# A change to a kernel

A Trainium2 kernel in Tile. Each change is traced through the code before it is run; then its result is given, and at the end why.

## The inputs

From the reference program:

~~~python
D_MODEL = 1024
BATCH = 1
SEQ = 1024
DEPTH = 1
MIX_WIDTH = D_MODEL
ATTN_WIDTH = MIX_WIDTH // 2
POOL_WIDTH = MIX_WIDTH - ATTN_WIDTH
HEAD_DIM = 64
N_HEADS = ATTN_WIDTH // HEAD_DIM
POOL_WINDOWS = (2, 4, 8, 16)
N_POOL_GROUPS = len(POOL_WINDOWS)
POOL_GROUP = POOL_WIDTH // N_POOL_GROUPS
D_FF = 4 * D_MODEL
PLE_DIM = 256
Q_BLOCK = 128
LN_EPS = 1e-5
RMS_EPS = 1e-6
DN_ALPHA = float((2 * DEPTH) ** 0.25)
DN_BETA = float((8 * DEPTH) ** -0.25)
PROJ_WIDTH = 3 * ATTN_WIDTH + POOL_WIDTH
kernel_name = "hymba_stickbreak_pool_deepnorm"
_first_inputs = setup_inputs
_narrow_inputs = setup_inputs
~~~

The reference program's inputs, by name, type and shape:

~~~text
x: float32 [1, 1024, 1024]
p: float32 [1, 1, 1024, 256]
emb_ln_g: float32 [1024]
emb_ln_b: float32 [1024]
w_in: float32 [1, 1024, 2048]
attn_out_g: float32 [1, 512]
w_pool: float32 [1, 4, 128, 128]
pool_scale: float32 [1, 512]
w_out: float32 [1, 1024, 1024]
ln1_g: float32 [1, 1024]
ln1_b: float32 [1, 1024]
w_up: float32 [1, 1024, 4096]
w_down: float32 [1, 4096, 1024]
ln2_g: float32 [1, 1024]
ln2_b: float32 [1, 1024]
w_ple: float32 [1, 256, 1024]
w_ple_gate: float32 [1, 1024, 1024]
ln3_g: float32 [1, 1024]
ln3_b: float32 [1, 1024]
~~~

## The kernel

This version passes the check below. Parts that the changes do not touch are left out, as marked.

~~~python
from contextlib import ExitStack
import concourse.bass as bass
import concourse.tile as tile
from concourse import mybir
from concourse.masks import make_identity
from concourse._compat import with_exitstack
F32 = mybir.dt.float32
F32R = mybir.dt.float32r
AF = mybir.ActivationFunctionType
ALU = mybir.AluOpType
AX = mybir.AxisListType
PSUM = bass.MemoryType.PSUM
DRAM = bass.MemoryType.DRAM
P = 128
S = 1024
D = 1024
NT = S // P
NK = D // P
CH = 512
NH = 8
HD = 64
FF = 4096
NF = FF // P
WINDOWS = (2, 4, 8, 16)
PAD = 16
ALPHA = float(2 ** 0.25)
LN_EPS = 1e-5
RMS_EPS = 1e-6
@with_exitstack
def hymba_layer(ctx: ExitStack, tc: tile.TileContext, x, p, emb_g, emb_b, w_in, attn_g, w_pool,
                pool_scale, w_out, ln1_g, ln1_b, w_up, w_down, ln2_g, ln2_b, w_ple, w_gate,
                ln3_g, ln3_b, out):
    nc = tc.nc
    V, A, G, T = nc.vector, nc.scalar, nc.gpsimd, nc.tensor
    x, out, p = x[0], out[0], p[0, 0]
    w_in, w_pool, w_out, w_up, w_down = w_in[0], w_pool[0], w_out[0], w_up[0], w_down[0]
    w_ple, w_gate = w_ple[0], w_gate[0]
    const = ctx.enter_context(tc.tile_pool(name="const", bufs=1))
    small = ctx.enter_context(tc.tile_pool(name="small", bufs=4))
    sb = ctx.enter_context(tc.tile_pool(name="sb", bufs=1))
    pspool = ctx.enter_context(tc.tile_pool(name="ps", bufs=1, space=PSUM))
    dram = ctx.enter_context(tc.tile_pool(name="dram", bufs=1, space=DRAM))
    BUFS = {"X": 8, "K": 14, "ra": 6, "at": 4, "VS": 3, "DG": 1, "wr": 2, "wt": 4}
    def slot(tag, name, dt=F32):
        return sb.tile([P, 1024], dt, name=name, tag=tag, bufs=BUFS[tag])
    def big(name):
        return sb.tile([P, 2048], F32R, name=name, tag="X", bufs=BUFS["X"])
    def bank(tag, name="bk"):
        return pspool.tile([P, CH], F32, name=name, tag=tag, bufs=2)
    def split(src, h, l, eng=None):
        A.copy(out=h, in_=src)
        (eng or V).tensor_tensor(out=l, in0=src, in1=h.bitcast(F32), op=ALU.subtract)
    def mm3(ps, lh, ll, rh, rl, start, stop, **kw):
        T.matmul(ps, lhsT=lh, rhs=rh, start=start, stop=False, **kw)
        T.matmul(ps, lhsT=lh, rhs=rl, start=False, stop=False, **kw)
        T.matmul(ps, lhsT=ll, rhs=rh, start=False, stop=stop, **kw)
    def load(dst, src):
        nc.sync.dma_start(out=dst, in_=src)
    def load_split(src, h, l, shape=None, eng=None):
        raw = slot("wr", "wraw")
        load(raw.rearrange(*shape[:1], **shape[1]) if shape else raw, src)
        split(raw, h, l, eng)
    def load_rows(tag, vec, name):
        t = slot(tag, name)
        load(t, vec.unsqueeze(0).broadcast_to([P, D]))
        return t
    def col_block(w, c0):
        h, l = slot("wt", "wh", F32R), slot("wt", "wl", F32R)
        sh = ("p (k c) -> p k c", dict(c=P))
        load_split(w[:, c0:c0 + P].rearrange("(k p) c -> p k c", p=P), h, l, sh)
        return h.rearrange(sh[0], **sh[1]), l.rearrange(sh[0], **sh[1])
    def norm_stats(src, tag="", st=None):
        if st is None:
            st = small.tile([P, 2, 6], F32, name="st", tag="st" + tag)
            for n in range(2):
                V.bn_stats(out=st[:, n, :], in_=src[:, n * CH:(n + 1) * CH])
        mv = small.tile([P, 2], F32, name="mv", tag="mv" + tag)
        V.bn_aggr(out=mv, in_=st)
        var = small.tile([P, 1], F32, name="var", tag="var" + tag)
        V.tensor_scalar_add(out=var, in0=mv[:, 1:2], scalar1=LN_EPS)
        rs = small.tile([P, 1], F32, name="rs", tag="rs" + tag)
        G.tensor_tensor(out=rs, in0=var, in1=mhalf[:, 0:1], op=ALU.pow)
        return mv, rs
    def norm_apply(src, dst, g, b, stats, done=None):
        mv, rs = stats
        parts = [slice(0, CH), slice(CH, D)] if done else [slice(0, D)]
        for cs in parts:
            V.scalar_tensor_tensor(out=dst[:, cs], in0=src[:, cs], scalar=mv[:, 0:1],
                                   in1=g[:, cs], op0=ALU.subtract, op1=ALU.mult)
        for cs in parts:
            V.scalar_tensor_tensor(out=dst[:, cs], in0=dst[:, cs], scalar=rs, in1=b[:, cs],
                                   op0=ALU.mult, op1=ALU.add)
            if done:
                done(cs)
    def layer_norm(src, dst, g, b, tag="", st=None, done=None):
        norm_apply(src, dst, g, b, norm_stats(src, tag, st), done)
    def transposed(src, tags, k0, n):
        tp = bank(tags, "tp")
        for j in range(n):
            T.transpose(tp[:, j * P:(j + 1) * P], src[:, (k0 + j) * P:(k0 + j + 1) * P], ident)
        return tp[:, 0:n * P].rearrange("p (k t) -> p k t", t=P)
    ident = const.tile([P, P], F32, name="ident")
    make_identity(nc, ident)
    mhalf = const.tile([P, 16], F32, name="mhalf")
    V.memset(mhalf, -0.5)
    rc = const.tile([P, 16], F32, name="rc")
    for i in range(16):
        V.memset(rc[:, i:i + 1], 1.0 / (i + 1))
    hm = const.tile([P, 2], F32, name="hm")
# ... lines 110 to 112 left out
    eps = const.tile([P, 1], F32, name="eps")
    V.memset(eps, RMS_EPS)
    osc = const.tile([P, NK], F32, name="osc")
    xspill = dram.tile([NT, P, D], F32, name="xspill")
    xh = [[big("xh").rearrange("p (k t) -> p k t", t=CH) for _ in range(2)] for _ in range(2)]
    xl = [[big("xl").rearrange("p (k t) -> p k t", t=CH) for _ in range(2)] for _ in range(2)]
    def x_ap(parts, k, c):
        return parts[c][k // 4][:, k % 4, :]
    wv, xt, xn = [], {}, {}
    for kk in range(4):
        wv.append((slot("at" if kk < 2 else "ra", "wvh", F32R),
                   slot("at" if kk < 2 else "ra", "wvl", F32R)))
    vspill = dram.tile([NT, P, D], F32, name="vspill")
    mspill = dram.tile([NK, P, S], F32, name="mspill")
    def fetch0(i):
        xt[i] = slot("K", "xt")
        load(xt[i], x[i * P:(i + 1) * P, :])
    def fetch_wv(kk):
        load_split(w_in[kk * 256:(kk + 1) * 256, 1024:1536]
                   .rearrange("(k p) c -> p k c", p=P), *wv[kk],
                   ("p (k c) -> p k c", dict(c=CH)), G if kk else V)
    def norm0(i):
        xn[i] = slot("K", "xn")
        layer_norm(xt[i], xn[i], g0, b0)
        ts = slice(i % 4 * P, (i % 4 + 1) * P)
        for q in range(2):
            tp = transposed(xn[i], "b4", 4 * q, 4)
            split(tp, xh[i // 4][q][:, :, ts], xl[i // 4][q][:, :, ts])
    def values(i):
        ts = slice(i % 4 * P, (i % 4 + 1) * P)
        pv = bank("b0", "pv")
        for k in range(NK):
            wh, wl = wv[k // 2]
            cs = slice(k % 2 * CH, (k % 2 + 1) * CH)
            mm3(pv, x_ap(xh, k, i // 4)[:, ts], x_ap(xl, k, i // 4)[:, ts], wh[:, cs], wl[:, cs],
                k == 0, k == NK - 1)
        vst = slot("ra", "vst", F32R)
        parts = vst.rearrange("p (h w d) -> p h w d", w=2, d=HD)
        split(pv.rearrange("p (h d) -> p h d", d=HD), parts[:, :, 0, :], parts[:, :, 1, :])
        load(vspill[i], vst.bitcast(F32))
    class Stream:
        def __init__(self):
            self.parts, self.names, self.due, self.rate = [], [], 0.0, 0.0
        def add(self, steps, name=None):
            self.parts.append(steps)
            self.names.append(name)
        def run(self, n):
            while n > 0 and self.parts:
                if next(self.parts[0], None) is None:
                    self.parts.pop(0)
                    self.names.pop(0)
                else:
                    n -= 1
        def share(self, amount):
            self.due += amount * self.rate
            self.run(int(self.due))
            self.due -= int(self.due)
        def until(self, name):
            while name in self.names:
                self.run(1)
        def finish(self):
            self.run(1 << 30)
# ... lines 175 to 181 left out
    def fetch(c0):
        if c0 not in loaded:
            loaded[c0] = col_block(w_in, c0)
    def proj_chunk(c0, c, evacuate):
        fetch(c0)
        wh, wl = loaded[c0]
        pq = bank("b0", "pq")
        for k in range(NK):
            mm3(pq, wh[:, k, :], wl[:, k, :], x_ap(xh, k, c), x_ap(xl, k, c),
                k == 0, k == NK - 1)
            if k == 1 and blocks.index(c0) + 1 < len(blocks):
                fetch(blocks[blocks.index(c0) + 1])
            if k == NK - 1:
                evacuate(slice(c * CH, (c + 1) * CH), pq)
            yield True
    def queries_keys(pr):
        t = {}
        def q_out(cs, pq):
            if "qs" not in t:
                t["qs"] = [slot("K", "qs", F32R) for _ in range(2)]
            for j in range(2):
                r, r2, qs = rows[j], rows[1 - j], t["qs"][j]
                A.copy(out=qs[r, cs], in_=pq[r])
                V.tensor_tensor(out=qs[r2, cs], in0=pq[r], in1=qs.bitcast(F32)[r, cs],
                                op=ALU.subtract)
        def k_out(cs, pq):
            if "kl" not in t:
                t["kl"] = [slot("K", "kl", F32R) for _ in range(2)]
                t["kh"] = [slot("K", "kh", F32R) for _ in range(2)]
                for j in range(2):
                    G.memset(t["kl"][j].bitcast(F32)[rows[1 - j], :], 0.0)
            for j in range(2):
                r, kh = rows[j], t["kh"][j]
                hf = kh.bitcast(F32)
                A.copy(out=kh[r, cs], in_=pq[r])
                V.tensor_tensor(out=t["kl"][j][r, cs], in0=pq[r], in1=hf[r, cs], op=ALU.subtract)
                nc.sync.dma_start(out=hf[rows[1 - j], cs], in_=hf[r, cs])
# ... lines 219 to 222 left out
    def head_parts(t, j):
        return t["qs"][j], t["kh"][j], t["kl"][j]
    pspill = dram.tile([NT, P, D], F32, name="pspill")
    def embed_start(half):
        praw = slot("VS", "praw").rearrange("p (i e) -> p i e", e=256)
        load(praw, p[half * CH:(half + 1) * CH, :].rearrange("(i q) e -> q i e", q=P))
        if half == 0:
            for k in range(2):
                pw.append((slot("K", "pwh", F32R), slot("K", "pwl", F32R)))
                load_split(w_ple[k * P:(k + 1) * P, :], *pw[k])
        ph, pl = [slot("K", nm, F32R).rearrange("p (k t) -> p k t", t=CH) for nm in ("ph", "pl")]
        for i in range(4):
            ts = slice(i * P, (i + 1) * P)
            split(transposed(praw[:, i, :], "b6", 0, 2), ph[:, :, ts], pl[:, :, ts])
        pt.append((ph, pl))
    def embed(i):
        ts = slice(i % 4 * P, (i % 4 + 1) * P)
        ph, pl = pt[i // 4]
        pe = slot("wt" if i < 4 else "VS", "pe")
        for c in range(2):
            cs = slice(c * CH, (c + 1) * CH)
            ps = bank("b2", "pe")
            for k in range(2):
                mm3(ps, ph[:, k, ts], pl[:, k, ts], pw[k][0][:, cs], pw[k][1][:, cs],
                    k == 0, k == 1)
            A.copy(out=pe[:, cs], in_=ps)
        embedded[i] = pe
    def leave_embed(i):
        load(pspill[i], embedded[i])
# ... lines 252 to 254 left out
    def leave0(i):
        load(xspill[i], xn[i])
    with tc.manual_schedule(engines={mybir.EngineType.SP}):
# ... lines 258 to 295 left out
    V.tensor_copy(out=diag[:, S - P:S], in_=ident)
    oraw = {}
    RATES = (0.37, 0.6)
    AHEAD = 3
    def head_values(pr, j):
        vs, h = slot("VS", "vs", F32R), 2 * pr + j
        load(vs.bitcast(F32).rearrange("p (t d) -> p t d", d=P),
             vspill[:, :, h * P:(h + 1) * P].rearrange("t p d -> p t d"))
        return vs.rearrange("p (t d) -> p t d", d=P)
    class Tile:
        def __init__(self, pr, j, t):
            self.pr, self.j, self.t, self.n = pr, j, t, (t + 1) * P
# ... lines 308 to 326 left out
        V.tensor_tensor_scan(out=rr[:, 0:n][:, ::-1], data0=rr[:, 0:n][:, ::-1],
                             data1=diag[:, S - n:S][:, ::-1], initial=0.0,
                             op0=ALU.mult, op1=ALU.add)
        G.tensor_tensor(out=aa[:, 0:n - 1], in0=aa[:, 0:n - 1], in1=rr[:, 1:n], op=ALU.mult)
# ... lines 331 to 346 left out
    def gather(k):
# ... lines 348 to 354 left out
        ob = small.tile([HD, 2 * P], F32, name="ob", bufs=2)
        A.copy(out=ob, in_=o[HD:P, 0:2 * P])
        if k.pr not in oraw:
            oraw[k.pr] = slot("K", "oraw")
        V.tensor_tensor(out=oraw[k.pr][rows[k.j], (k.t - 1) * P:(k.t + 1) * P],
                        in0=o[0:HD, 0:2 * P], in1=ob, op=ALU.add)
    def rms_square(pr):
        sq[pr] = slot("ra", "sq")
        A.activation(out=sq[pr], in_=oraw[pr], func=AF.Square)
    def rms_stats(pr):
        pm = bank("b6", "pm")[:, 0:2 * NT]
        for i in range(NT):
            T.matmul(pm[:, 2 * i:2 * i + 2], lhsT=sq[pr][:, i * P:(i + 1) * P], rhs=hm,
                     start=True, stop=True)
        rs = small.tile([P, 2 * NT], F32, name="rms", bufs=2)
        A.activation(out=rs, in_=pm, func=AF.Identity, bias=eps)
        G.tensor_tensor(out=rs, in0=rs, in1=mhalf, op=ALU.pow)
        ms[pr] = slot("K", "ms")
        G.tensor_copy(out=ms[pr].rearrange("p (n d) -> p n d", d=HD),
                      in_=rs.unsqueeze(2).broadcast_to([P, 2 * NT, HD]))
    def rms_apply(pr, c):
        cs = slice(c * CH, (c + 1) * CH)
        pb = bank("b6", "pb")
        for i in range(4):
            T.transpose(pb[:, i * P:(i + 1) * P],
                        ms[pr][:, (4 * c + i) * P:(4 * c + i + 1) * P], ident)
        V.scalar_tensor_tensor(out=oraw[pr][:, cs], in0=oraw[pr][:, cs],
                               scalar=osc[:, pr:pr + 1], in1=pb, op0=ALU.mult, op1=ALU.mult)
        if pr < 3 and c:
            load(mspill[pr], oraw[pr])
    pooled = {}
    def pool_steps(g):
        t = {}
        def u_out(cs, pq):
            if not t:
                t["h"], t["l"] = slot("K", "uh", F32R), slot("K", "ul", F32R)
            split(pq, t["h"][:, cs], t["l"][:, cs])
        return [proj_chunk(1536 + g * P, c, u_out) for c in range(2)] + [pool_group(g, t)]
    def pool_group(g, t):
        uh, ul = t["h"], t["l"]
        w = WINDOWS[g]
        wpr = small.tile([P, P], F32, name="wpr", bufs=1)
        load(wpr, w_pool[g])
        wph = small.tile([P, P], F32R, name="wph", bufs=1)
        wpl = small.tile([P, P], F32R, name="wpl", bufs=1)
        split(wpr, wph, wpl)
        y = slot("K", "y")
        for c in range(2):
            cs = slice(c * CH, (c + 1) * CH)
            pp = bank("b0", "pp")
            mm3(pp, wph, wpl, uh[:, cs], ul[:, cs], True, True)
            A.activation(out=y[:, cs], in_=pp, func=AF.Identity, scale=osc[:, 4 + g:5 + g])
            yield True
        s, n = y, 1
        while n < w:
            s2 = slot("K", "s2")
            G.tensor_tensor(out=s2[:, n:], in0=s[:, n:], in1=s[:, 0:S - n], op=ALU.add)
            A.copy(out=s2[:, 0:n], in_=s[:, 0:n])
            s, n = s2, 2 * n
        d = pooled[g] = slot("K", "pooled")
        V.scalar_tensor_tensor(out=d, in0=s, scalar=1.0 / w, in1=y, op0=ALU.mult,
                               op1=ALU.subtract)
        e = small.tile([P, 16], F32, name="e", bufs=2)
        V.tensor_tensor(out=e[:, 0:w - 1], in0=s[:, 0:w - 1], in1=rc[:, 0:w - 1], op=ALU.mult)
        V.tensor_tensor(out=d[:, 0:w - 1], in0=e[:, 0:w - 1], in1=y[:, 0:w - 1],
                        op=ALU.subtract)
        if g:
            load(mspill[4 + g], d)
    sq, ms = {}, {}
    tiles = [Tile(pr, j, t) for pr in range(4) for j in range(2) for t in range(NT)]
    groups = [pool_steps(g) for g in (3, 2, 1, 0)]
    for g in range(4):
        fill.add(groups[g][0])
        if g:
            fill.add(groups[g - 1][2])
        fill.add(groups[g][1])
    fill.add(groups[3][2])
    later = {}
    with tc.manual_schedule(engines={mybir.EngineType.PE}):
        for n in range(-AHEAD, len(tiles)):
            if n >= 0:
                k = tiles[n]
                turn(k)
            if n + AHEAD < len(tiles):
                ahead = tiles[min(n + AHEAD + 1, len(tiles) - 1)]
                if ahead.j == 0 and ahead.t % 4 == 0:
                    fill.until((ahead.pr, ahead.t // 4))
                weigh(tiles[n + AHEAD])
            fill.rate = RATES[0] if n < 48 else RATES[1]
            if n < 0:
                fill.run(3)
            else:
# ... lines 447 to 449 left out
                for f, *args in later.pop(n, ()):
                    f(*args)
                if k.j == 1 and k.t == NT - 1:
                    rms_square(k.pr)
                    later.setdefault(n + 2, []).append((rms_stats, k.pr))
# ... lines 455 to 460 left out
        rms_apply(3, 1)
    mixh, mixl = {}, {}
    NG = NF // 2
    korder = (7, 6, 5, 4, 0, 1, 2, 3)
    def mix(k):
        both = big("mix")
        mixh[k], mixl[k] = both[:, 0:S], both[:, S:2 * S]
        raw = pooled[0] if k == 4 else oraw[3] if k == 3 else None
        if raw is None:
            raw = slot("K", "mraw")
            load(raw, mspill[k])
        split(raw, mixh[k], mixl[k])
    OPS = {"p1": ("a11", "b11"), "p2": ("a12", "b21"), "p3": ("s4", "b22"), "p4": ("a22", "t4"),
           "p5": ("s1", "t1"), "p6": ("s2", "t2"), "p7": ("s3", "t3")}
    L, R = slice(0, CH), slice(CH, S)
    def tt(eng, o, i0, i1, op=ALU.subtract):
        eng.tensor_tensor(out=o, in0=i0, in1=i1, op=op)
    xb = {}
    def x_pair(name):
        xb[name] = [[slot("K", name + w, F32R).rearrange("p (k t) -> p k t", t=CH)
                     for _ in range(2)] for w in "hl"]
    def x_op(name, k):
        h, l = xb[name]
        if name[0] == "t":
            return h[:, k, :], l[:, k, :]
        return h[k // 2][:, k % 2, :], l[k // 2][:, k % 2, :]
    def x_split(name, tp, ts):
        h, l = xb[name]
        for m in range(2):
            split(tp[:, 2 * m:2 * m + 2, :], h[m][:, :, ts], l[m][:, :, ts])
    xval = {}
    tokens = "p (k t) -> p k t"
    def normed(i, tps):
        t = i % 4
        ts = slice(t * P, (t + 1) * P)
        xval[i] = slot("ra" if i < 6 else "K", "xval")
        if i < 4:
            for cs, name, tp in zip((L, R), ("b11", "b21"), tps):
                A.copy(out=xval[i][:, cs].rearrange(tokens, t=P), in_=tp)
                x_split(name, tp, ts)
            return
        x_sum("t1", t, tps)
        x_sum("t2", t, tps)
        if i > 5:
            x_parts("t2", t)
        x_split("b22", tps[1], ts)
    def x_sum(name, t, tps=None, eng=V):
        b11, b21, t1, t2 = [xval[i][:, cs] for i in (t, t + 4) for cs in (L, R)]
        v = lambda u: u.rearrange(tokens, t=P)
        if name == "t1":
            tt(V, v(t1), tps[0], v(b11))
        elif name == "t2":
            tt(V, v(t2), tps[1], v(t1))
        elif name == "t3":
            tt(eng, b11, t2, b11)
        else:
            tt(eng, b21, b21, t2)
    def x_parts(name, t, eng=V):
        if name not in xb:
            xb[name] = [big(name + w).rearrange(tokens, t=CH) for w in "hl"]
        b11, b21, t1, t2 = [xval[i][:, cs] for i in (t, t + 4) for cs in (L, R)]
        ts = slice(t * P, (t + 1) * P)
        split({"t1": t1, "t2": t2, "t3": b11, "t4": b21}[name].rearrange(tokens, t=P),
              xb[name][0][:, :, ts], xb[name][1][:, :, ts], eng)
    wraw, wop = {}, {}
    def up_load(g, f):
        wraw[g, f] = slot("wr" if f == 0 else "DG", "uraw")
        load(wraw[g, f].rearrange("p (k c) -> p k c", c=P),
             w_up[:, (2 * g + f) * P:(2 * g + f + 1) * P].rearrange("(k p) c -> p k c", p=P))
    def up_high(g, names, val, tag):
        h, l = slot(tag, "uh", F32R), slot(tag, "ul", F32R)
        A.copy(out=h, in_=val)
        for name, cs in zip(names, (L, R)):
            wop[g, name] = h[:, cs], l[:, cs]
        return lambda: tt(V, l, val, h.bitcast(F32))
    lows = {}
    def up_first_high(g, tag="at"):
        lows[g, 0] = up_high(g, ("a11", "a12"), wraw[g, 0], tag)
    def up_s21(g):
        r1, r2 = wraw[g, 0], wraw[g, 1]
        s21 = wraw[g, 2] = slot("VS", "s21")
        tt(V, s21[:, R], r2[:, L], r2[:, R], ALU.add)
        tt(V, s21[:, L], s21[:, R], r1[:, L])
    def up_s21_high(g):
        lows[g, 1] = up_high(g, ("s2", "s1"), wraw[g, 2], "wt")
    def up_s3(g):
        tt(V, wraw[g, 1][:, L], wraw[g, 0][:, L], wraw[g, 1][:, L])
    def up_s3_high(g):
        lows[g, 2] = up_high(g, ("s3", "a22"), wraw[g, 1], "wt")
    def up_s4(g):
        tt(V, wraw[g, 0][:, R], wraw[g, 0][:, R], wraw[g, 2][:, L])
    def up_s4_high(g):
        both = slot("VS", "s4", F32R)
        wop[g, "s4"] = both[:, L], both[:, R]
        val = wraw[g, 0][:, R]
        A.copy(out=both[:, L], in_=val)
        lows[g, 3] = lambda: tt(V, both[:, R], val, both.bitcast(F32)[:, L])
    hspill = dram.tile([NG, P, 7 * CH], F32, name="hspill")
    tspill = dram.tile([NG, P, 4 * CH], F32, name="tspill")
    rspill = dram.tile([NT, P, D], F32, name="rspill")
    dsum = {}
    def down_fetch(g):
        dsum[g] = [slot("K", "draw") for _ in range(2)]
        for f in range(2):
            load(dsum[g][f], w_down[(2 * g + f) * P:(2 * g + f + 1) * P, :])
    def down_sums(g):
        r = dsum[g]
        tt(G, r[0][:, L], r[0][:, R], r[0][:, L])
        tt(G, r[0][:, R], r[1][:, R], r[0][:, R])
        tt(G, r[1][:, R], r[1][:, R], r[0][:, L])
        tt(G, r[1][:, L], r[1][:, L], r[1][:, R])
    def down_out(g):
        for n, (f, cs) in enumerate(((1, R), (0, L), (0, R), (1, L))):
            load(tspill[g, :, n * CH:(n + 1) * CH], dsum[g][f][:, cs])
    hid, ups = {}, {}
    def hidden(g, n):
        if (g, n) not in hid:
            hid[g, n] = slot("ra", "hid%d" % n)
        return hid[g, n]
    def square(o):
        A.activation(out=o, in_=o, func=AF.Square)
    def relu2(o, src=None):
        A.activation(out=o, in_=o if src is None else src, func=AF.Relu)
        square(o)
    def quarter(g, name):
        n, cs = {"a11": (0, L), "a12": (0, R), "s2": (1, L), "s1": (1, R), "s4": (2, L),
                 "s3": (2, R), "a22": (3, L), "a21": (3, R)}[name]
        return hidden(g, n)[:, cs]
    def up(g, name):
        a, b = OPS[name]
        wh, wl = wop[g, a]
        ab = "b4" if g % 2 == 0 else "b0"
        key = {"p5": "B", "p3": "B", "p2": "C"}.get(name, "A")
        first = name in ("p1", "p5", "p2")
        if first:
            ups[g, key] = bank("b2" if key == "B" else ab, "pu")
        for k in range(4):
            xh1, xl1 = x_op(b, k)
            ks = slice(k * P, (k + 1) * P)
            mm3(ups[g, key], wh[:, ks], wl[:, ks], xh1, xl1, first and k == 0, True,
                skip_group_check=not first or k > 0)
    def keep(g, name):
        A.copy(out=quarter(g, name), in_=ups[g, "A"])
    def take(g, name, key):
        o = quarter(g, name)
        tt(V, o, ups[g, key], o, ALU.add)
    def hidden_sums(g, n):
        q = lambda name: quarter(g, name)
        if n == 0:
            tt(V, q("s1"), q("a21"), q("a22"), ALU.add)
            tt(V, q("s2"), q("s1"), q("a11"))
        else:
            tt(V, q("s4"), q("a12"), q("s2"))
            tt(V, q("s3"), q("a11"), q("a21"))
    def hidden_out(g, n):
        load(hspill[g, :, n * S:min(n * S + S, 7 * CH)],
             hidden(g, n)[:, L] if n == 3 else hidden(g, n))
    g1 = load_rows("VS", ln1_g[0], "g1")
    b1 = load_rows("VS", ln1_b[0], "b1")
    x_pair("b11")
    x_pair("b21")
    xr = {}
    accs = ("b0", "b2", "b4")
    engines = {"V": V, "G": G}
    takes = ("VVVVVVVV", "GVGVGVGV", "GGGGGGVG")
    for i in range(3):
        xr[i] = slot("at", "xr")
        load(xr[i], xspill[i])
    for r0 in range(0, NT, 3):
        tiles = range(r0, min(NT, r0 + 3))
        acc = {(i, c): bank(accs[i - r0], "acc") for i in tiles for c in range(2)}
        if r0 == 3:
            x_pair("b22")
        for n, k in enumerate(korder):
            wh, wl = slot("wt", "wh", F32R), slot("wt", "wl", F32R)
            load_split(w_out[k * P:(k + 1) * P, :], wh, wl, eng=engines[takes[r0 // 3][n]])
            if r0 == 0:
                mix(k)
            for i in tiles:
                ts = slice(i * P, (i + 1) * P)
                for c in range(2):
                    cs = slice(c * CH, (c + 1) * CH)
                    mm3(acc[i, c], mixh[k][:, ts], mixl[k][:, ts], wh[:, cs], wl[:, cs],
                        n == 0, n == NK - 1)
        if r0 + 3 >= NT:
            for name in ("t2", "t1", "t3", "t4"):
                for t in range(2):
                    if name > "t2":
                        x_sum(name, t)
                    if name < "t4":
                        x_parts(name, t)
            up_load(0, 0)
            up_load(1, 0)
            up_load(0, 1)
            up_first_high(0)
            lows[0, 0]()
            up_first_high(1, "wt")
            up_s21(0)
            break
        for i in tiles:
            for c in range(2):
                cs = slice(c * CH, (c + 1) * CH)
                V.scalar_tensor_tensor(out=xr[i][:, cs], in0=xr[i][:, cs], scalar=ALPHA,
                                       in1=acc[i, c], op0=ALU.mult, op1=ALU.add)
            layer_norm(xr[i], xr[i], g1, b1)
            tps = [transposed(xr[i], "b6", 4 * q, 4) for q in range(2)]
            normed(i, tps)
            load(rspill[i], xr[i])
            if i + 3 < NT:
                xr[i + 3] = slot("at", "xr")
                load(xr[i + 3], xspill[i + 3])
    ET = mybir.EngineType
    with tc.manual_schedule(engines={ET.PE, ET.DVE, ET.Activation, ET.Pool}):
        stats = {}
        for i in (6, 7):
            for c in range(2):
                cs = slice(c * CH, (c + 1) * CH)
                V.scalar_tensor_tensor(out=xr[i][:, cs], in0=xr[i][:, cs], scalar=ALPHA,
                                       in1=acc[i, c], op0=ALU.mult, op1=ALU.add)
            stats[i] = norm_stats(xr[i])
        lows[1, 0]()
        up(0, "p1")
        up(0, "p2")
        norm_apply(xr[6], xr[6], g1, b1, stats[6])
        for t in range(2):
            x_parts("t4", t)
        keep(0, "a11")
        take(0, "a11", "C")
        up(1, "p1")
        keep(1, "a11")
        up_s21_high(0)
        relu2(quarter(0, "a11"))
        norm_apply(xr[7], xr[7], g1, b1, stats[7])
        up(1, "p2")
        tps = [transposed(xr[6], "b6", 4 * q, 4) for q in range(2)]
        normed(6, tps)
        lows[0, 1]()
        tps = [transposed(xr[7], "b2", 4 * q, 4) for q in range(2)]
        normed(7, tps)
        for i in (6, 7):
            load(rspill[i], xr[i])
        for t in (2, 3):
            x_sum("t4", t, eng=G)
            x_parts("t1", t)
        take(1, "a11", "C")
        up_s3(0)
        up_s3_high(0)
        for t in (2, 3):
            x_sum("t3", t)
            x_parts("t3", t)
        lows[0, 2]()
        relu2(quarter(1, "a11"))
        for t in (2, 3):
            x_parts("t4", t, G)
        up_s4(0)
        up_s4_high(0)
        lows[0, 3]()
        down_fetch(0)
    NS = NG // 2
    stages = (("p1", "p2"), ("p6", "p5"), ("p3", "p7"), ("p4",))
    raws = (("at", "at"), ("K", "wr"), ("wt", "wt"), ("ra", "at"))
    draw, dop, dlow = {}, {}, {}
    def down_load(s, j, q):
        g = 2 * s + q
        for side in range(2):
            raw = draw[g, j, side] = slot(raws[j][q], "draw%d" % j)
            w1, w2 = [w_down[(2 * g + f) * P:(2 * g + f + 1) * P, :] for f in range(2)]
            if side == 0:
                load(raw[:, 0:CH if j == 3 else S], hspill[g, :, j * S:min(j * S + S, 7 * CH)])
            elif j == 1:
                load(raw, tspill[g, :, 0:2 * CH])
            else:
                t3, t4 = tspill[g, :, 2 * CH:3 * CH], tspill[g, :, 3 * CH:4 * CH]
                for cs, src in zip((L, R), ((w1[:, L], w2[:, L]), None, (w2[:, R], t3),
                                            (t4,))[j]):
                    load(raw[:, cs], src)
    def down_high(s, j, q):
        g = 2 * s + q
        for side in range(2):
            raw = draw[g, j, side]
            if j == 3:
                both = slot("K", "dop", F32R)
                h, l, raw = both[:, L], both[:, R], raw[:, L]
            elif j == 2:
                h, l = slot("K", "doph", F32R), slot("K", "dopl", F32R)
            else:
                both = big("dop")
                h, l = both[:, 0:S], both[:, S:2 * S]
            A.copy(out=h, in_=raw)
            if side:
                tt(G, l, raw, h.bitcast(F32))
            else:
                dlow[g, j] = l, raw, h.bitcast(F32)
            for name, cs in zip(stages[j], (L, R)):
                dop[g, OPS[name][side]] = h[:, cs], l[:, cs]
    def down_low(s, j, q):
        tt(V, *dlow[2 * s + q, j])
    xtags = ["DG", "VS", "VS", "VS", "ra", "ra", "ra", "ra"]
    xres = {}
    def fetch_rows(i):
        xres[i] = slot(xtags[i], f"xres{i}")
        load(xres[i], rspill[i])
    ALL = {ET.PE, ET.DVE, ET.Activation, ET.Pool, ET.SP}
    started = set()
    def into(r, t, c, src):
        i, cs = 4 * r + t, slice(c * CH, (c + 1) * CH)
        if (i, c) in started:
            V.tensor_tensor(out=xres[i][:, cs], in0=xres[i][:, cs], in1=src, op=ALU.add)
        else:
            started.add((i, c))
            V.scalar_tensor_tensor(out=xres[i][:, cs], in0=xres[i][:, cs], scalar=ALPHA,
                                   in1=src, op0=ALU.mult, op1=ALU.add)
    takers = {"p1": (0, 0), "p6": (0, 1), "p7": (1, 1), "p4": (1, 0), "p5": (1, 1), "p3": (0, 1),
              "p2": (0, 0)}
    sums = {}
    def down(s, name, t):
        a, b = OPS[name]
        ts = slice(t * P, (t + 1) * P)
        first = name in ("p1", "p5", "p2")
        key = "A" if name in ("p1", "p6", "p7", "p4") else "C" if name == "p2" else "B"
        if first:
            sums[t, key] = bank("b0" if key == "C" or key == "B" and t > 1 else
                                "b6" if key == "B" else "b2" if t < 2 else "b4", "pd")
        ps = sums[t, key]
        for q in range(2):
            (ah, al), (bh, bl) = dop[2 * s + q, a], dop[2 * s + q, b]
            mm3(ps, ah[:, ts], al[:, ts], bh, bl, first and q == 0, True,
                skip_group_check=not first or q > 0)
        r, c = takers[name]
        into(r, t, c, ps)
    SEQ = [("p1", t) for t in range(4)]
    SEQ += [(name, t) for t in range(4) for name in ("p2", "p6")]
    SEQ += [(name, t) for name in ("p5", "p3", "p7", "p4") for t in range(4)]
    PLAN = {0: [("h", 0, 2, 0)], 1: [("d", 1, 1, 0)], 2: [("l", 0, 2, 0), ("d", 1, 0, 0)],
            3: [("h", 0, 2, 1), ("d", 1, 1, 1)], 5: [("l", 0, 2, 1)], 7: [("h", 0, 3, 0)],
# ... lines 796 to 801 left out
    FIRST = {6: [("h", 0, 2, 0)], 8: [("l", 0, 2, 0), ("h", 0, 2, 1)], 10: [("l", 0, 2, 1)],
             12: [("h", 0, 3, 0), ("d", 1, 0, 0)], 13: [("l", 0, 3, 0)],
             14: [("h", 0, 3, 1), ("d", 1, 1, 0)], 15: [("l", 0, 3, 1), ("d", 1, 0, 1)],
             16: [("h", 1, 0, 0)], 17: [("d", 1, 1, 1)], 18: [("l", 1, 0, 0)],
             20: [("h", 1, 0, 1), ("d", 1, 2, 0)], 21: [("l", 1, 0, 1)],
             22: [("h", 1, 1, 0)], 23: [("d", 1, 2, 1)], 24: [("l", 1, 1, 0)],
             25: [("h", 1, 1, 1), ("d", 1, 3, 0)], 26: [("d", 1, 3, 1)], 27: [("l", 1, 1, 1)]}
    def beside(s, n):
        plan = (PLAN if s else FIRST).get(n, ())
        for what, nx, j, q in plan:
            if s + nx < NS:
                acts[what](s + nx, j, q)
    with tc.manual_schedule(engines=ALL):
        for g in range(NG):
            n1, n2 = g + 1 if g + 1 < NG else None, g + 2 if g + 2 < NG else None
            m = g if g < 4 else g + 1
            up(g, "p6")
            keep(g, "a21")
            if g:
                relu2(quarter(g - 1, "a21"))
                up_s4_high(g)
                lows[g, 2]()
                if n1:
                    lows[n1, 0]()
            if n1:
                up_load(n1, 1)
                down_sums(m)
            else:
                for i in range(3):
                    fetch_rows(i)
                down_load(0, 1, 0)
            up(g, "p5")
            if g:
                lows[g, 3]()
                hidden_sums(g - 1, 0)
                hidden_out(g - 1, 1)
            if n2:
                up_load(n2, 0)
            if not n1:
                down_high(0, 0, 0)
                down_load(0, 1, 1)
            up(g, "p7")
            keep(g, "a22")
            take(g, "a22", "B")
            if g:
                hidden_sums(g - 1, 1)
# ... lines 848 to 850 left out
            if m + 1 < NG:
                down_fetch(m + 1)
            if not n1:
                down_low(0, 0, 0)
                relu2(quarter(g, "a22"))
                down_high(0, 0, 1)
            if n1:
                if g:
                    up(n1, "p1")
                    keep(n1, "a11")
                relu2(quarter(g, "a22"))
                up_s21(n1)
                if g:
                    up(n1, "p2")
                    take(n1, "a11", "C")
                up_s21_high(n1)
                if not n2:
                    for q in range(2):
                        down_load(0, 0, q)
            up(g, "p4")
            relu2(quarter(g, "a12"), ups[g, "A"])
            hidden_out(g, 0)
            hidden_out(g, 3)
            if g == 3:
                down_sums(4)
            if n1:
                if g:
                    relu2(quarter(n1, "a11"))
                lows[n1, 1]()
                up_s3(n1)
            else:
                down_low(0, 0, 1)
                down_high(0, 1, 0)
            up(g, "p3")
            take(g, "a21", "B")
            if n1:
                up_s4(n1)
                up_s3_high(n1)
                if n2:
                    up_first_high(n2)
            else:
                down_low(0, 1, 0)
# ... lines 893 to 895 left out
            if g == 3:
                down_out(4)
                down_fetch(5)
        for s in range(NS - 1):
            for n, (name, t) in enumerate(SEQ):
                down(s, name, t)
                if s == 0:
                    g = NG - 1
                    if n == 0:
                        relu2(quarter(g, "a21"))
                        down_low(0, 1, 1)
                        down_load(0, 2, 1)
# ... lines 908 to 910 left out
                    if n == 2:
                        for i in range(4, NT):
                            fetch_rows(i)
                    if n == 3:
# ... lines 915 to 917 left out
    gw, graw = [], []
    tags = iter(["at"] * 4 + ["wt"] * 4)
    g2 = load_rows("K", ln2_g[0], "g2")
    b2 = load_rows("K", ln2_b[0], "b2")
    def gate_rest(k):
        h, l = gw[k]
        G.tensor_tensor(out=l, in0=graw[k], in1=h.bitcast(F32), op=ALU.subtract)
    def gate_weights(k):
        if k < 4:
            gw.append((slot(next(tags), "gwh", F32R), slot(next(tags), "gwl", F32R)))
        else:
            both = big("gw")
            gw.append((both[:, 0:D], both[:, D:2 * D]))
        graw.append(slot("ra" if k % 4 < 2 else "wr", "graw"))
        load(graw[k], w_gate[k * P:(k + 1) * P, :])
        A.copy(out=gw[k][0], in_=graw[k])
    for k in range(4):
        gate_weights(k)
        gate_rest(k)
    x2 = {}
    def norm2(i):
        layer_norm(xres[i], xres[i], g2, b2, "2")
    def turn2(i):
        both = big("x2")
        x2[i] = [both[:, w * S:(w + 1) * S].rearrange("p (k t) -> p k t", t=P) for w in range(2)]
        tps = [transposed(xres[i], "b0", 4 * q, 4) for q in range(2)]
        for q, tp in enumerate(tps):
            A.copy(out=x2[i][0][:, 4 * q:4 * q + 4, :], in_=tp)
        return tps
    def rest2(i, tps):
        for q, tp in enumerate(tps):
            ks = slice(4 * q, 4 * q + 4)
            V.tensor_tensor(out=x2[i][1][:, ks, :], in0=tp, in1=x2[i][0].bitcast(F32)[:, ks, :],
                            op=ALU.subtract)
    def gate(i, sg, pe, cs, c, eng):
        (xh2, xl2) = x2[i]
        pg = bank("b6" if c % 2 else "b4", "pg")[:, 0:cs.stop - cs.start]
        for k in range(NK):
            mm3(pg, xh2[:, k, :], xl2[:, k, :], gw[k][0][:, cs], gw[k][1][:, cs],
                k == 0, k == NK - 1)
        A.activation(out=sg[:, cs], in_=pg, func=AF.Sigmoid)
        eng.tensor_tensor(out=sg[:, cs], in0=sg[:, cs], in1=pe[:, cs], op=ALU.mult)
    def merge(i, sg, cs):
        V.scalar_tensor_tensor(out=xres[i][:, cs], in0=xres[i][:, cs], scalar=ALPHA,
                               in1=sg[:, cs], op0=ALU.mult, op1=ALU.add)
    def store(i, cs):
        load(out[i * P:(i + 1) * P, cs], xres[i][:, cs])
    halves = (slice(0, CH), slice(CH, D))
    quarters = [slice(c, c + 256) for c in range(0, D, 256)]
    with tc.manual_schedule(engines={mybir.EngineType.PE, mybir.EngineType.DVE}):
# ... lines 968 to 974 left out
        with tc.manual_schedule(engines={mybir.EngineType.Pool}):
# ... lines 976 to 1008 left out
        st = small.tile([P, 4, 6], F32, name="st", tag="st4")
        for c, cs in enumerate(quarters):
# ... lines 1011 to 1014 left out
_INS = ['x', 'p', 'emb_ln_g', 'emb_ln_b', 'w_in', 'attn_out_g', 'w_pool', 'pool_scale', 'w_out',
        'ln1_g', 'ln1_b', 'w_up', 'w_down', 'ln2_g', 'ln2_b', 'w_ple', 'w_ple_gate',
        'ln3_g', 'ln3_b']
_OUTS = [((1, 1024, 1024), 'float32')]
def kernel(**inputs):
# ... lines 1020 to 1026 left out
    for name in _INS:
        a = _np.ascontiguousarray(inputs[name])
        arrays[f"in_{name}_dram"] = a
        args.append(nc.dram_tensor(f"in_{name}_dram", a.shape, _mybir.dt.from_np(a.dtype), kind="ExternalInput").ap())
    for i, (shape, dtype) in enumerate(_OUTS):
        dt = _mybir.dt.from_np(_np.dtype(dtype))
        args.append(nc.dram_tensor(f"out_{i}_dram", shape, dt, kind="ExternalOutput").ap())
# ... lines 1034 to 1039 left out
~~~

## The check

Each version is built for the chip and then run in the instruction-level simulator with its race detector on. The run must end, and the outputs must be finite and agree with the reference within bounds. A version can fail by a data race, a semaphore race, a deadlock, NaN or inf, wrong values, a read of memory that it has not written, or a refusal by the build. The simulator fills memory that was never written with NaN and refuses most reads of bytes that still belong to an earlier tile. Tile gives a tile its slot at its first write; tiles of one tag take their slots in the order in which the code first writes them, while other ready work may be reordered; a deadlock over slots is found when the kernel is built.

## Change 1, to the kernel above

~~~diff
--- before.py
+++ after.py
@@ -56,8 +56,8 @@
         T.matmul(ps, lhsT=ll, rhs=rh, start=False, stop=stop, **kw)
     def load(dst, src):
         nc.sync.dma_start(out=dst, in_=src)
-    def load_split(src, h, l, shape=None, eng=None):
-        raw = slot("wr", "wraw")
+    def load_split(src, h, l, shape=None, eng=None, raw=None):
+        raw = slot("wr", "wraw") if raw is None else raw
         load(raw.rearrange(*shape[:1], **shape[1]) if shape else raw, src)
         split(raw, h, l, eng)
     def load_rows(tag, vec, name):
@@ -501,9 +501,8 @@
             return
         x_sum("t1", t, tps)
         x_sum("t2", t, tps)
-        if i > 5:
-            x_parts("t2", t)
-        x_split("b22", tps[1], ts)
+        if i < 6:
+            x_split("b22", tps[1], ts)
     def x_sum(name, t, tps=None, eng=V):
         b11, b21, t1, t2 = [xval[i][:, cs] for i in (t, t + 4) for cs in (L, R)]
         v = lambda u: u.rearrange(tokens, t=P)
@@ -515,16 +514,24 @@
             tt(eng, b11, t2, b11)
         else:
             tt(eng, b21, b21, t2)
-    def x_parts(name, t, eng=V):
+    def x_part(name, t):
         if name not in xb:
             xb[name] = [big(name + w).rearrange(tokens, t=CH) for w in "hl"]
         b11, b21, t1, t2 = [xval[i][:, cs] for i in (t, t + 4) for cs in (L, R)]
         ts = slice(t * P, (t + 1) * P)
-        split({"t1": t1, "t2": t2, "t3": b11, "t4": b21}[name].rearrange(tokens, t=P),
-              xb[name][0][:, :, ts], xb[name][1][:, :, ts], eng)
+        val = {"t1": t1, "t2": t2, "t3": b11, "t4": b21}[name].rearrange(tokens, t=P)
+        return val, xb[name][0][:, :, ts], xb[name][1][:, :, ts]
+    def x_high(name, *ts):
+        for t in ts:
+            val, h, l = x_part(name, t)
+            A.copy(out=h, in_=val)
+    def x_low(name, *ts, eng=V):
+        for t in ts:
+            val, h, l = x_part(name, t)
+            tt(eng, l, val, h.bitcast(F32))
     wraw, wop = {}, {}
     def up_load(g, f):
-        wraw[g, f] = slot("wr" if f == 0 else "DG", "uraw")
+        wraw[g, f] = slot("DG" if f else "wr" if g else "VS", "uraw")
         load(wraw[g, f].rearrange("p (k c) -> p k c", c=P),
              w_up[:, (2 * g + f) * P:(2 * g + f + 1) * P].rearrange("(k p) c -> p k c", p=P))
     def up_high(g, names, val, tag):
@@ -532,13 +539,13 @@
         A.copy(out=h, in_=val)
         for name, cs in zip(names, (L, R)):
             wop[g, name] = h[:, cs], l[:, cs]
-        return lambda: tt(V, l, val, h.bitcast(F32))
+        return lambda eng=V: tt(eng, l, val, h.bitcast(F32))
     lows = {}
     def up_first_high(g, tag="at"):
         lows[g, 0] = up_high(g, ("a11", "a12"), wraw[g, 0], tag)
     def up_s21(g):
         r1, r2 = wraw[g, 0], wraw[g, 1]
-        s21 = wraw[g, 2] = slot("VS", "s21")
+        s21 = wraw[g, 2] = slot("VS" if g else "wr", "s21")
         tt(V, s21[:, R], r2[:, L], r2[:, R], ALU.add)
         tt(V, s21[:, L], s21[:, R], r1[:, L])
     def up_s21_high(g):
@@ -586,19 +593,19 @@
         n, cs = {"a11": (0, L), "a12": (0, R), "s2": (1, L), "s1": (1, R), "s4": (2, L),
                  "s3": (2, R), "a22": (3, L), "a21": (3, R)}[name]
         return hidden(g, n)[:, cs]
-    def up(g, name):
+    def up(g, name, cols=slice(0, CH)):
         a, b = OPS[name]
         wh, wl = wop[g, a]
         ab = "b4" if g % 2 == 0 else "b0"
         key = {"p5": "B", "p3": "B", "p2": "C"}.get(name, "A")
         first = name in ("p1", "p5", "p2")
-        if first:
+        if first and cols.start == 0:
             ups[g, key] = bank("b2" if key == "B" else ab, "pu")
         for k in range(4):
             xh1, xl1 = x_op(b, k)
             ks = slice(k * P, (k + 1) * P)
-            mm3(ups[g, key], wh[:, ks], wl[:, ks], xh1, xl1, first and k == 0, True,
-                skip_group_check=not first or k > 0)
+            mm3(ups[g, key][:, cols], wh[:, ks], wl[:, ks], xh1[:, cols], xl1[:, cols],
+                first and k == 0, True, skip_group_check=not first or k > 0)
     def keep(g, name):
         A.copy(out=quarter(g, name), in_=ups[g, "A"])
     def take(g, name, key):
@@ -622,7 +629,7 @@
     xr = {}
     accs = ("b0", "b2", "b4")
     engines = {"V": V, "G": G}
-    takes = ("VVVVVVVV", "GVGVGVGV", "GGGGGGVG")
+    takes = ("VVVVVVVV", "GVGVGVGV", "GGVGGGVG")
     for i in range(3):
         xr[i] = slot("at", "xr")
         load(xr[i], xspill[i])
@@ -631,31 +638,36 @@
         acc = {(i, c): bank(accs[i - r0], "acc") for i in tiles for c in range(2)}
         if r0 == 3:
             x_pair("b22")
-        for n, k in enumerate(korder):
-            wh, wl = slot("wt", "wh", F32R), slot("wt", "wl", F32R)
-            load_split(w_out[k * P:(k + 1) * P, :], wh, wl, eng=engines[takes[r0 // 3][n]])
-            if r0 == 0:
-                mix(k)
-            for i in tiles:
-                ts = slice(i * P, (i + 1) * P)
-                for c in range(2):
-                    cs = slice(c * CH, (c + 1) * CH)
-                    mm3(acc[i, c], mixh[k][:, ts], mixl[k][:, ts], wh[:, cs], wl[:, cs],
-                        n == 0, n == NK - 1)
-        if r0 + 3 >= NT:
-            for name in ("t2", "t1", "t3", "t4"):
-                for t in range(2):
-                    if name > "t2":
-                        x_sum(name, t)
-                    if name < "t4":
-                        x_parts(name, t)
+        final = r0 + 3 >= NT
+        if final:
             up_load(0, 0)
-            up_load(1, 0)
             up_load(0, 1)
             up_first_high(0)
             lows[0, 0]()
-            up_first_high(1, "wt")
-            up_s21(0)
+        wo = {}
+        for n, k in enumerate(korder):
+            wo[k] = slot("wt", "wh", F32R), slot("wt", "wl", F32R)
+            raw = None
+            if final and n > 5:
+                raw = sb.tile([P, 2048], F32, name="wraw2", tag="X", bufs=BUFS["X"])[:, 0:D]
+            load_split(w_out[k * P:(k + 1) * P, :], *wo[k], eng=engines[takes[r0 // 3][n]],
+                       raw=raw)
+            if r0 == 0:
+                mix(k)
+            if final and n == NK - 2:
+                continue
+            for i in tiles:
+                for m in (n - 1, n) if final and n == NK - 1 else (n,):
+                    km, ts = korder[m], slice(i * P, (i + 1) * P)
+                    wh, wl = wo[km]
+                    for c in range(2):
+                        cs = slice(c * CH, (c + 1) * CH)
+                        mm3(acc[i, c], mixh[km][:, ts], mixl[km][:, ts], wh[:, cs], wl[:, cs],
+                            m == 0, m == NK - 1)
+        if final:
+            x_high("t2", 0, 1)
+            x_low("t2", 0, 1)
+            up_load(1, 0)
             break
         for i in tiles:
             for c in range(2):
@@ -669,53 +681,6 @@
             if i + 3 < NT:
                 xr[i + 3] = slot("at", "xr")
                 load(xr[i + 3], xspill[i + 3])
-    ET = mybir.EngineType
-    with tc.manual_schedule(engines={ET.PE, ET.DVE, ET.Activation, ET.Pool}):
-        stats = {}
-        for i in (6, 7):
-            for c in range(2):
-                cs = slice(c * CH, (c + 1) * CH)
-                V.scalar_tensor_tensor(out=xr[i][:, cs], in0=xr[i][:, cs], scalar=ALPHA,
-                                       in1=acc[i, c], op0=ALU.mult, op1=ALU.add)
-            stats[i] = norm_stats(xr[i])
-        lows[1, 0]()
-        up(0, "p1")
-        up(0, "p2")
-        norm_apply(xr[6], xr[6], g1, b1, stats[6])
-        for t in range(2):
-            x_parts("t4", t)
-        keep(0, "a11")
-        take(0, "a11", "C")
-        up(1, "p1")
-        keep(1, "a11")
-        up_s21_high(0)
-        relu2(quarter(0, "a11"))
-        norm_apply(xr[7], xr[7], g1, b1, stats[7])
-        up(1, "p2")
-        tps = [transposed(xr[6], "b6", 4 * q, 4) for q in range(2)]
-        normed(6, tps)
-        lows[0, 1]()
-        tps = [transposed(xr[7], "b2", 4 * q, 4) for q in range(2)]
-        normed(7, tps)
-        for i in (6, 7):
-            load(rspill[i], xr[i])
-        for t in (2, 3):
-            x_sum("t4", t, eng=G)
-            x_parts("t1", t)
-        take(1, "a11", "C")
-        up_s3(0)
-        up_s3_high(0)
-        for t in (2, 3):
-            x_sum("t3", t)
-            x_parts("t3", t)
-        lows[0, 2]()
-        relu2(quarter(1, "a11"))
-        for t in (2, 3):
-            x_parts("t4", t, G)
-        up_s4(0)
-        up_s4_high(0)
-        lows[0, 3]()
-        down_fetch(0)
     NS = NG // 2
     stages = (("p1", "p2"), ("p6", "p5"), ("p3", "p7"), ("p4",))
     raws = (("at", "at"), ("K", "wr"), ("wt", "wt"), ("ra", "at"))
@@ -760,6 +725,7 @@
     def fetch_rows(i):
         xres[i] = slot(xtags[i], f"xres{i}")
         load(xres[i], rspill[i])
+    ET = mybir.EngineType
     ALL = {ET.PE, ET.DVE, ET.Activation, ET.Pool, ET.SP}
     started = set()
     def into(r, t, c, src):
@@ -812,12 +778,93 @@
             if s + nx < NS:
                 acts[what](s + nx, j, q)
     with tc.manual_schedule(engines=ALL):
+        stats, tps = {}, {}
+        def finish_rows(i):
+            for c in range(2):
+                cs = slice(c * CH, (c + 1) * CH)
+                V.scalar_tensor_tensor(out=xr[i][:, cs], in0=xr[i][:, cs], scalar=ALPHA,
+                                       in1=acc[i, c], op0=ALU.mult, op1=ALU.add)
+            stats[i] = norm_stats(xr[i])
+        def b22_parts(i, w):
+            ts = slice(i % 4 * P, (i % 4 + 1) * P)
+            h, l = xb["b22"]
+            for m in range(2):
+                src, hm_ = tps[i][1][:, 2 * m:2 * m + 2, :], h[m][:, :, ts]
+                if w == 0:
+                    A.copy(out=hm_, in_=src)
+                else:
+                    tt(V, l[m][:, :, ts], src, hm_.bitcast(F32))
+        H0, H1 = slice(0, CH // 2), slice(CH // 2, CH)
+        up_s21(0)
+        x_high("t1", 0, 1)
+        up_first_high(1, "wt")
+        x_low("t1", 0, 1, eng=G)
+        finish_rows(6)
+        up_s21_high(0)
+        up(0, "p1")
+        lows[0, 1]()
+        lows[1, 0](G)
+        finish_rows(7)
+        keep(0, "a11")
+        up(0, "p2")
+        norm_apply(xr[6], xr[6], g1, b1, stats[6])
+        up(1, "p1")
+        keep(1, "a11")
+        take(0, "a11", "C")
+        norm_apply(xr[7], xr[7], g1, b1, stats[7])
+        up(1, "p2")
+        for t in (0, 1):
+            x_sum("t3", t, eng=G)
+        for t in (0, 1):
+            x_sum("t4", t, eng=G)
+        tps[6] = [transposed(xr[6], "b6", 4 * q, 4) for q in range(2)]
+        up(0, "p6", H0)
+        normed(6, tps[6])
+        x_high("t2", 2)
+        b22_parts(6, 0)
+        tps[7] = [transposed(xr[7], tag, 4 * q, 4) for q, tag in enumerate(("b2", "b4"))]
+        normed(7, tps[7])
+        x_high("t2", 3)
+        x_low("t2", 2)
+        b22_parts(7, 0)
+        x_low("t2", 3)
+        up(0, "p5", H0)
+        for t in (2, 3):
+            x_sum("t4", t, eng=G)
+        x_high("t1", 2, 3)
+        b22_parts(7, 1)
+        up_s3(0)
+        x_low("t1", 2, 3)
+        up(0, "p6", H1)
+        keep(0, "a21")
+        up_s3_high(0)
+        x_high("t3", 0, 1)
+        x_low("t3", 0, 1, eng=G)
+        for t in (2, 3):
+            x_sum("t3", t)
+        lows[0, 2]()
+        x_high("t3", 2, 3)
+        x_high("t4", 2, 3)
+        x_low("t3", 2, 3)
+        x_high("t4", 0, 1)
+        up(0, "p5", H1)
+        x_low("t4", 0, 1, 2, 3, eng=G)
+        take(1, "a11", "C")
+        up_s4(0)
+        relu2(quarter(0, "a11"))
+        b22_parts(6, 1)
+        up_s4_high(0)
+        lows[0, 3]()
+        relu2(quarter(1, "a11"))
+        down_fetch(0)
+        for i in (6, 7):
+            load(rspill[i], xr[i])
         for g in range(NG):
             n1, n2 = g + 1 if g + 1 < NG else None, g + 2 if g + 2 < NG else None
             m = g if g < 4 else g + 1
-            up(g, "p6")
-            keep(g, "a21")
             if g:
+                up(g, "p6")
+                keep(g, "a21")
                 relu2(quarter(g - 1, "a21"))
                 up_s4_high(g)
                 lows[g, 2]()
@@ -830,8 +877,8 @@
                 for i in range(3):
                     fetch_rows(i)
                 down_load(0, 1, 0)
-            up(g, "p5")
             if g:
+                up(g, "p5")
                 lows[g, 3]()
                 hidden_sums(g - 1, 0)
                 hidden_out(g - 1, 1)
~~~

### Trace

1. Hunks in order.
- `load_split` takes an optional `raw`.
- `normed` drops `x_parts("t2")` and skips `x_split("b22")` for i of 6 and 7.
- `x_parts` becomes `x_part`, `x_high` (Activation) and `x_low` (Vector or Pool).
- `up_load(0,0)` moves to tag VS, and s21 of g=0 moves to wr.
- `up` gains `cols`.
- `takes` changes at one place.
- The last w_out pass loads two raws in tag X and runs the last two k together per row. The t1, t3 and t4 work leaves it.
- The tail block is replaced by one under `manual_schedule(engines=ALL)`, SP included. It splits p6 and p5 of g=0 into H0 and H1.
- The g loop skips p6, `keep(a21)` and p5 for g=0.

2. Final w_out pass. For n=6 the loop hits `continue`, and for n=7 it runs m=6 then m=7. The start flag is `m == 0`, met only at n=0, and stop is met at m=7. All eight k are summed once. wt has 4 slots and n=6 and n=7 hold two each, so that fits. The raws of n=6,7 use an F32 X tile of 2048 columns, sliced to 1024, which matches `slot`'s width. This closes.

3. Tags VS, wr and DG. VS holds g1, b1 and uraw(0,0), which is 3 of 3. s4(0) comes after `norm_apply(xr[7]...)`, the last reader of g1 and b1. wr holds (1,0) and s21(0). `up_load(2,0)` comes after `up_s4(0)`, the last reader of s21. No blockage here.

4. Who writes each operand before its first read?
- p6 H0 reads t2 columns 0:256, written by `x_high("t2", 0, 1)` and `x_low("t2", 0, 1)`.
- p5 H0 reads t1 of t=0,1, written at the head of the block.
- p6 H1 follows `x_low("t2", 3)`, and p5 H1 follows `x_low("t1", 2, 3)`.
- p7, p4 and p3 come later than all t3, t4 and b22 parts.
- `x_sum("t3")` for t=2,3 overwrites b11 only after `normed(6)` and `normed(7)` read it.

Values are in order. Pool operands here are in SBUF, legal for that engine. `b22_parts` reads PSUM on Activation and Vector only.

5. PSUM slots. b4 holds ups[0,A] and ups[0,C]. The second transpose of xr[7] wants b4 and gets C's slot once `take(0, "a11", "C")` is done, which stands earlier on Vector. b2 holds acc[7,0] and acc[7,1], both freed by `finish_rows(7)`. The transpose and then ups[0,B] take them. b6 holds the two transposes of xr[6]. No cycle here.

6. Written bits under the halved p5. `first and k == 0` is true for H0 and again for H1, both in the one bank ups[0,B]. The Trainium skill's PSUM page states that a `first_mm` matmul clears the bits of the whole 2 KiB bank on the quadrants written, not the data. So H1's start clears H0's bits. `take(0, "a22", "B")` still reads correct data. Then `up(0, "p3")` accumulates with start False over all 512 columns. On columns 0:256 its first matmul overwrites p5's sum, while columns 256:512 add. `take(g, "a21", "B")` then lacks p5 for those tokens. This is a value fault, certain if the run gets that far. p6 in bank A has no start, so its halves are fine.

7. Tag K, 14 slots. b11, b21 and b22 hold 12, and xval[6] and xval[7] hold 2. `down_fetch(0)` needs two. The last readers of xval[6,7] are the t1, t2 parts and sums, all emitted earlier. It closes.

8. Tag ra, 6 slots: `xval[i] = slot("ra" if i < 6 else "K", "xval")`, so xval[0..5] fill all six on entry. The block's first ra write is `keep(0, "a11")`, creating hid(0,0). Does it get a slot? xval[4] and xval[5] hold t1 and t2 of t=0,1. Their last readers are `x_sum("t3")` and `x_sum("t4")` for 0,1 on Pool. Pool's earlier work is `x_low("t1")`, `lows[1, 0](G)` and the pows of rows 6 and 7, and none waits for that keep. So Activation stalls there but Pool frees xval[4] and xval[5]. hid(0,0) takes one and hid(1,0) of `keep(1, "a11")` the other.

9. The next ra first write is `keep(0, "a21")`. `quarter` maps a21 to `(3, R)`, so `hidden(0, 3)` is a new tile. The six slots at that point are xval[0], xval[1], xval[2], xval[3], hid(0,0) and hid(1,0). Can any be released?
- hid(0,0) is read later by `relu2` and `hidden_out(0, 0)`. hid(1,0) is also used later.
- xval[0] and xval[1] hold b11 and b21 of t=0,1, read by `x_high("t3", 0, 1)` and `x_high("t4", 0, 1)`.
- xval[2] and xval[3] are read by `x_high("t3", 2, 3)` and `x_high("t4", 2, 3)`.

All four `x_high` calls are `A.copy` and stand after `keep(0, "a21")`, also an `A.copy`.

10. Could Activation issue those `x_high` copies first? The block is inside `manual_schedule(engines=ALL)`, and ALL contains `ET.Activation`, so its written order is kept. The keep waits for a slot whose release needs later copies on the same queue. The written order of Activation is kept by hand here, so nothing passes it.

11. Was this cycle present before? The old block had t3 of t=0,1 done in the w_out pass and `x_parts("t4", t)` for 0,1 before `keep(0, "a11")`. `keep(0, "a21")` came only in the g loop, after every x part, when all xval were dead. The move of `keep(0, "a21")` ahead of the t3 and t4 copies creates the cycle. `BUFS["ra"]` stays 6.

12. Left-out lines (`turn`, `weigh`, parts of the g loop) lie outside this sequence and cannot free xval[0..3].

13. Ranking. The slot cycle on ra is met at build, on every schedule that keeps Activation's order. The cleared bits of bank B would give wrong a21 values only if the build ended. The forecast is a deadlock over slots, with wrong values as the second possibility.

Verdict before the run: it deadlocks (chance of passing: 3 in 100).

### Result

The version deadlocked.

~~~text
DeadlockException: Deadlock detected!
Tile hid3_4790 (needed by I-4791, InstTensorCopy from kernel.py::610) is waiting for a slot of tag 'ra' of pool 'sb' (bufs=6); all of that tag's slots are held by hid0_4658, hid0_4688, xval_4049, xval_4086, xval_4123, xval_4362.
Tile uraw_4847 (needed by I-4848, InstDMACopy from kernel.py::58) is waiting for a slot of tag 'DG' of pool 'sb' (bufs=1); all of that tag's slots are held by uraw_4446.
If the tiles on a line above must be live at the same time, raise bufs= for their tag or give some of them another tag.
  line 1081, in kernel: with _tile.TileContext(nc, schedule_with_timeline_sim=True) as tc:
~~~

## Trying a fix

Steps 9 and 10 found it: hid3_4790 is `keep(0, "a21")` at the six-slot tag ra, four slots being xval. uraw_4847 is `up_load(1, 1)`, waiting behind it for uraw_4446. The keep must follow the t4 copies. Step 6's second clear of bank B is mended too.

~~~diff
--- before.py
+++ after.py
@@ -599,6 +599,6 @@
         ab = "b4" if g % 2 == 0 else "b0"
         key = {"p5": "B", "p3": "B", "p2": "C"}.get(name, "A")
-        first = name in ("p1", "p5", "p2")
-        if first and cols.start == 0:
+        first = name in ("p1", "p5", "p2") and cols.start == 0
+        if first:
             ups[g, key] = bank("b2" if key == "B" else ab, "pu")
         for k in range(4):
@@ -837,5 +837,4 @@
         x_low("t1", 2, 3)
         up(0, "p6", H1)
-        keep(0, "a21")
         up_s3_high(0)
         x_high("t3", 0, 1)
@@ -850,4 +849,5 @@
         up(0, "p5", H1)
         x_low("t4", 0, 1, 2, 3, eng=G)
+        keep(0, "a21")
         take(1, "a11", "C")
         up_s4(0)
~~~

All t3 and t4 copies now precede the keep on Activation, and Pool's `x_low` releases xval[0] without waiting for it. Bank A is still read before p7. The second half of p5 finds clear bits and overwrites, so p3 adds on all 512 columns. The remaining risk is another slot cycle or a left-out line; the recounts of X, K, wt, VS and the PSUM tags close. Chance of passing: 85 in 100.

The patched version passed the check.

The run confirms that the two edits together pass the check; the patched version was not run on a chip. Neither edit was run alone, so neither is proven by itself. The patch cures the slot cycle and gives up the early place of `keep(0, "a21")`, which now waits for at least the first of Pool's t4 lows. "The keep must follow the t4 copies" is too wide: one `xval` row with no reader left is enough, so finishing one row's t3 and t4 earlier is another place to mend.

## Why change 1 failed

When all slots of a tag are held and the writing engine's order is fixed by hand, a tile that needs a slot at its first write can have it only if some holder's readers can all finish without later work of the writing engine. The rule comes from slots being given at first write and from the hand-kept Activation order. Before the change, the t3 and t4 parts all stood ahead of this keep, which came in the g loop.

The second rule is that no other start may fall in a bank, on the same quadrants, while a sum there is still to be added to, as in the Trainium skill's PSUM page. Before the change p5 ran over all 512 columns with a single start, so nothing could clear its bits between its halves and p3.

On a chip. The build stops while the instructions are being ordered, so no program exists and nothing reaches a chip.

The trace in hindsight. Steps 8 to 10 decided the case, and they hold.

Step 6 named a second fault that was never run by itself, because the build stopped first. The patched version makes `first` depend on `cols.start == 0`, which leaves one start in the bank. The second half of p5 then overwrites where the bits are clear, and p3 adds on every column. The pass agrees with that reading but does not show what the bits alone would have done.

Step 12 set the left-out lines aside, and the result agrees.

To carry over. When the first write of a new tile is moved earlier on an engine whose order is fixed by hand, or a holder's read is moved later, list the holders of its tag at that point and check that at least one has no reader that is, or waits for, later work of that same engine. The engine of the last reader alone is not enough to go by: here the last reader of `xval[0]` is an `x_low` on Pool, but it waits for an `x_high` behind the keep.
